# A change to a kernel

A Trainium2 kernel in raw Bass for eight cores. Each change is traced through the code before it is run; then its result is given, and at the end why.

## The inputs

From the reference program:

~~~python
D_MODEL = 1024
BATCH = 8
SEQ = 2048
DEPTH = 1
SSM_WIDTH = D_MODEL // 2
SSM_GROUP = 16
SSM_GROUPS = SSM_WIDTH // SSM_GROUP
SSM_STATE = 64
N_HEADS = 8
HEAD_DIM = 64
ATTN_WIDTH = N_HEADS * HEAD_DIM
KV_DIM = HEAD_DIM
IDX_HEADS = 4
IDX_DIM = 64
INDEX_TOPK = 256
Q_BLOCK = 128
N_BRANCH = 2
D_FF = -(-8 * D_MODEL // (3 * 256)) * 256
RMS_EPS = 1e-6
DT_MIN = 1e-3
DT_MAX = 1e-1
IN_SIZES = (SSM_WIDTH, ATTN_WIDTH, KV_DIM, KV_DIM, IDX_HEADS * IDX_DIM, IDX_DIM, IDX_HEADS, N_BRANCH * D_MODEL)
IN_COLS = sum(IN_SIZES)
IN_SPLITS = tuple(int(s) for s in np.cumsum(IN_SIZES)[:-1])
def setup_inputs(seed: int = 0) -> dict:
    key = jax.random.key(seed)
    ks = jax.random.split(key, 24)
    f32 = jnp.float32
    nrm = lambda k, shape, s: jax.random.normal(k, shape, f32) * s
    gain = lambda k, shape: 1.0 + 0.02 * jax.random.normal(k, shape, f32)
    Ld = DEPTH
    G, N, P = SSM_GROUPS, SSM_STATE, SSM_GROUP
    a_im = jnp.broadcast_to(math.pi * jnp.arange(N, dtype=f32), (Ld, G, N)) + 0.01 * jax.random.normal(ks[4], (Ld, G, N), f32)
    log_dt = jax.random.uniform(ks[5], (Ld, G), f32, math.log(DT_MIN), math.log(DT_MAX))
    return {
        "x": jax.random.normal(ks[0], (BATCH, SEQ, D_MODEL), f32),
        "norm1_g": gain(ks[1], (Ld, D_MODEL)),
        "w_in": nrm(ks[2], (Ld, D_MODEL, IN_COLS), D_MODEL ** -0.5),
        "A_re": -0.5 + 0.01 * jax.random.normal(ks[3], (Ld, G, N), f32),
        "A_im": a_im,
        "log_dt": log_dt,
        "B_re": nrm(ks[6], (Ld, G, N, P), (2 * P) ** -0.5),
        "B_im": nrm(ks[7], (Ld, G, N, P), (2 * P) ** -0.5),
        "C_re": nrm(ks[8], (Ld, G, P, N), (2 * N) ** -0.5),
        "C_im": nrm(ks[9], (Ld, G, P, N), (2 * N) ** -0.5),
        "D_skip": nrm(ks[10], (Ld, SSM_WIDTH), 1.0),
        "w_glu": nrm(ks[11], (Ld, SSM_WIDTH, SSM_WIDTH), SSM_WIDTH ** -0.5),
        "b_glu": nrm(ks[12], (Ld, SSM_WIDTH), 0.01),
        "q_norm_g": gain(ks[13], (Ld, HEAD_DIM)),
        "k_norm_g": gain(ks[14], (Ld, KV_DIM)),
        "idx_k_norm_g": gain(ks[15], (Ld, IDX_DIM)),
        "w_proj_ssm": nrm(ks[16], (Ld, SSM_WIDTH, D_MODEL), SSM_WIDTH ** -0.5),
        "w_proj_attn": nrm(ks[17], (Ld, ATTN_WIDTH, D_MODEL), ATTN_WIDTH ** -0.5),
        "w_out": nrm(ks[18], (Ld, D_MODEL, D_MODEL), D_MODEL ** -0.5),
        "norm2_g": gain(ks[19], (Ld, D_MODEL)),
        "w_ffn_gate": nrm(ks[20], (Ld, D_MODEL, D_FF), D_MODEL ** -0.5),
        "w_ffn_up": nrm(ks[21], (Ld, D_MODEL, D_FF), D_MODEL ** -0.5),
        "w_ffn_down": nrm(ks[22], (Ld, D_FF, D_MODEL), D_FF ** -0.5),
    }
~~~

## The kernel

This version passes the check below. Parts that the changes do not touch are left out, as marked.

~~~python
import math
import numpy as np
import concourse.bass as bass
import concourse.mybir as mybir
from concourse.bass_utils import run_bass_kernel_spmd
# ... lines 6 to 11 stand in the diff
L = 2048
D = 1024
NT = L // 128
DFF = 2816
NFC = DFF // 128
EPS = 1e-6
TM = 16
NM = L // TM
NS = 7
NEG = -30000.0
KSEL = 256
W_SCALE = (4 ** -0.5) * (64 ** -0.5)
class Region:
    def __init__(self, arena, start, end):
        self.arena, self.start, self.end, self.cur = arena, start, end, start
    def take(self, shape, dt):
        n = int(np.prod(shape[1:]))
        esz = 4 if dt in (F32, I32) else 2
        nb = (n * esz + 63) // 64 * 64
        off = self.cur
        self.cur += nb
        assert self.cur <= self.end, ("region overflow", shape, self.cur, self.end)
        v = self.arena[:, off // 2: off // 2 + (n * esz) // 2]
        if dt != BF16:
            v = v.bitcast(dt)
        if len(shape) == 3:
            v = v.rearrange("p (a b) -> p a b", a=shape[1])
        elif len(shape) == 4:
            v = v.rearrange("p (a b c) -> p a b c", a=shape[1], b=shape[2])
        elif len(shape) == 5:
            v = v.rearrange("p (a b c d) -> p a b c d", a=shape[1], b=shape[2], c=shape[3])
        if shape[0] < 128:
            v = v[0:shape[0]]
        return v
class Sig:
    def __init__(self, nc, name, plan):
        self.sem = nc.alloc_semaphore(name)
# ... lines 49 to 51 left out
    def up(self, key=None, n=1):
        self.n += n
        if key is not None:
            self.marks[key] = self.n
        return n
    def at(self, key):
        return self.plan[key] if self.plan is not None else 1
def build_pass(plans):
    nc = bass.Bass("TRN2", target_bir_lowering=False)
    sigs = {}
    def sig(name):
        s = Sig(nc, name, None if plans is None else plans[name])
        sigs[name] = s
        return s
    def din(name, shape):
        return nc.dram_tensor(name, list(shape), F32, kind="ExternalInput").ap()
# ... lines 68 to 92 left out
    arena = nc.alloc_sbuf_tensor("arena", [128, ARENA_BYTES // 2], BF16)
    psall = nc.alloc_psum_tensor("psall", [128, 8 * 512], F32)
    ps = [psall[:, i * 512:(i + 1) * 512] for i in range(8)]
# ... lines 96 to 102 left out
    RD_ = Region(arena, 102400, 130048)
# ... lines 104 to 114 left out
    yaT = ygT
# ... lines 116 to 121 left out
    wsg = RD_.take([128, NT, 4], F32)
    w_in_v = w_in.rearrange("(kc p) n -> p kc n", p=128)
    def tsl(tt):
        return slice(tt * 128, (tt + 1) * 128)
# ... lines 126 to 169 left out
    def phase_ab():
        S = Region(arena, OVER0, SCR1)
# ... lines 172 to 229 left out
        def act(e):
# ... lines 231 to 238 left out
            e.dma_start(out=AI, in_=A_im.rearrange("(st g2) n -> (g2 n) st", g2=2), allow_slow_non_contiguous=True).then_inc(lam_in.sem, 16)
            e.dma_start(out=AR, in_=A_re.rearrange("(st g2) n -> (g2 n) st", g2=2), allow_slow_non_contiguous=True).then_inc(lam_in.sem, 16)
# ... lines 241 to 247 left out
            for tt in range(NT):
# ... lines 249 to 251 left out
                e.activation(out=xnT[:, :, tsl(tt)], in_=psb(6 + tt % 2), func=AF.Copy).then_inc(xt.sem, xt.up(tt))
                if tt % 4 == 3:
                    for ct in range(4):
                        n = tt - 3 + ct
                        e.wait_ge(umm.sem, umm.at(n))
                        e.activation(out=uTp[:, ct, :, 32 * (tt // 4):32 * (tt // 4) + 32], in_=ps[2 + ct].rearrange("p (m j) -> p j m", j=16), func=AF.Copy).then_inc(uev.sem, uev.up(n))
# ... lines 258 to 260 left out
                if tt == 3:
                    e.wait_ge(ct_mm.sem, ct_mm.at("all"))
                    e.activation(out=CTr, in_=ps[0][:, 0:256].rearrange("p (s c) -> p s c", s=16), func=AF.Copy)
                    e.activation(out=CTi, in_=ps[0][:, 256:512].rearrange("p (s c) -> p s c", s=16), func=AF.Copy).then_inc(ac.sem, ac.up("ct"))
# ... lines 265 to 272 left out
        def chain(e):
# ... lines 274 to 285 left out
            e.tensor_tensor(out=EXK, in0=XD.unsqueeze(1).to_broadcast([128, 17, 16]), in1=IOK[:, 0:17].unsqueeze(2).to_broadcast([128, 17, 16]), op=ALU.mult).then_inc(ch.sem, ch.up())
# ... lines 287 to 363 left out
        def dve(e):
# ... lines 365 to 376 left out
            def norm(tt):
                b = tt % 3
                e.wait_ge(sqs.sem, sqs.at(tt))
                e.reciprocal(out=rs1[:, tt:tt + 1], in_=rt1[:, tt:tt + 1]).then_inc(rcp.sem, rcp.up(tt))
# ... lines 381 to 393 left out
        def pool(e):
# ... lines 395 to 404 left out
            e.tensor_copy(out=RHO, in_=RHO1.unsqueeze(2).to_broadcast([128, 16, 128])).then_inc(po.sem, po.up("rho"))
            e.wait_ge(po.sem, po.at("rho"))
            e.memset(RHO[:, :, 0:1], 0.0).then_inc(po.sem, po.up())
        def sp(e):
            e.dma_start(out=xbuf[0], in_=x[tsl(0), :]).then_inc(x_in[0].sem, 16)
            e.dma_start(out=g1b, in_=norm1_g.to_broadcast([128, D])).then_inc(g1_in.sem, 16)
            for tt in range(1, 4):
                e.dma_start(out=xbuf[tt], in_=x[tsl(tt), :]).then_inc(x_in[tt].sem, 16)
            for tt in range(4, NT):
                e.wait_ge(xn.sem, xn.at(tt - 4))
                e.dma_start(out=xbuf[tt % 4], in_=x[tsl(tt), :]).then_inc(x_in[tt % 4].sem, 16)
            for ct in range(4):
                e.wait_ge(uev.sem, uev.at(12 + ct))
                e.dma_start(out=scr_u[tsl(ct)], in_=uTp[:, ct]).then_inc(scr_w.sem, 16)
            e.wait_ge(scr_w.sem, 64)
            for k in range(16):
                i_ = 15 - k
                e.dma_start(out=U2[16 * (k % 8):16 * (k % 8) + 16, k // 8, :, :],
                            in_=bass.AP(scr_u.tensor, i_ * 128, [[2048, 16], [32768, 32], [1, 128]])).then_inc(u2_in.sem, 16)
# ... lines 424 to 429 left out
    def phase_s5():
# ... lines 431 to 447 left out
        di = sig("s5_di")
# ... lines 449 to 465 left out
        def pe(e):
# ... lines 467 to 472 left out
            for hf in range(2):
                e.wait_ge(w_ev.sem, w_ev.at(4 * hf + 3))
                for g in range(16):
                    pr, g2 = (16 * hf + g) // 2, g % 2
                    rows = slice(64 * g2, 64 * g2 + 64)
                    c0 = 2048 * hf + g2 * 1024 + (g // 2) * 128
# ... lines 479 to 482 left out
            for hf in range(2):
                e.wait_ge(k_ev.sem, k_ev.at(hf))
                for g in range(16):
                    pr, g2 = (16 * hf + g) // 2, g % 2
                    rows = slice(64 * g2, 64 * g2 + 64)
                    c0 = 2048 * hf + g2 * 1024 + (g // 2) * 128
# ... lines 489 to 505 left out
            for ct in range(4):
# ... lines 507 to 512 left out
                for g8 in range(8):
# ... lines 514 to 516 left out
                    for hj in range(2):
                        c0 = 2048 * (ct % 2) + g2 * 1024 + (g8 // 2) * 256 + hj * 128
# ... lines 519 to 539 left out
        def act(e):
            for blk in range(8):
                h, ri, ph = blk // 4, blk // 2 % 2, blk % 2
                e.wait_ge(w_tr.sem, w_tr.at(blk))
                e.activation(out=WT[:, h, ri, 8 * ph:8 * ph + 8, :], in_=psb(blk), func=AF.Copy).then_inc(w_ev.sem, w_ev.up(blk))
            for hf in range(2):
                e.wait_ge(m1_mm.sem, m1_mm.at(hf))
                e.activation(out=M01[:, 16 * hf:16 * hf + 16, :].rearrange("p (q g2) t -> p q g2 t", g2=2),
                             in_=psall[:, 2048 * hf:2048 * hf + 2048].rearrange("p (g2 q t) -> p q g2 t", g2=2, q=8), func=AF.Copy).then_inc(m1_ev.sem, m1_ev.up(hf))
            for ct in range(4):
                pv = psall[:, 2048 * (ct % 2):2048 * (ct % 2) + 2048]
# ... lines 551 to 553 left out
                e.activation(out=G1[ct % 2], in_=pv, func=AF.Square).then_inc(g_sq.sem, g_sq.up(ct))
                e.wait_ge(g_in.sem, g_in.at(ct))
                e.activation(out=G1[ct % 2], in_=G1[ct % 2], func=AF.Tanh, scale=GS * GC).then_inc(g_th.sem, g_th.up(ct))
            for oc in range(4):
                e.wait_ge(glu_mm.sem, glu_mm.at(oc))
                pv = psall[:, 2048 * (oc % 2):2048 * (oc % 2) + 2048].rearrange("p (j m) -> p m j", j=16)
                for c4 in range(4):
# ... lines 561 to 565 left out
                    e.activation(out=G1[0][:, csl(c4)].rearrange("p (m j) -> p m j", j=16), in_=pv[:, 32 * c4:32 * c4 + 32, :], func=AF.Tanh, scale=0.25, bias=bglu[:, oc:oc + 1]).then_inc(glu_sg.sem, glu_sg.up((oc, c4)))
        def dve(e):
            e.wait_ge(dp_in.sem, 32)
            e.tensor_scalar(out=bglu, in0=bglu, scalar1=0.5, scalar2=None, op0=ALU.mult).then_inc(bglu_ok.sem, bglu_ok.up("b"))
            e.tensor_tensor(out=DI, in0=ident_f[0:16, 0:16].unsqueeze(1).to_broadcast([16, 32, 16]), in1=Dp.unsqueeze(2).to_broadcast([16, 32, 16]), op=ALU.mult).then_inc(di.sem, di.up("di"))
            e.wait_ge(di.sem, di.at("di"))
            for hf in range(2):
# ... lines 573 to 577 left out
                e.tensor_tensor(out=krv[:, :, :, 0:16], in0=kv[:, :, :, 0:16], in1=DI[:, gs, :].rearrange("p (q g2) t -> p q g2 t", g2=2), op=ALU.add).then_inc(k_ev.sem, k_ev.up(hf))
            for hf in range(2):
                prs = slice(8 * hf, 8 * hf + 8)
                pv = psall[:, 2048 * hf:2048 * hf + 2048].rearrange("p (s r m) -> p s r m", s=8, r=2)
# ... lines 582 to 586 left out
                e.tensor_tensor(out=P1, in0=pv, in1=cn.unsqueeze(2).to_broadcast([128, 8, 2, 128]), op=ALU.mult).then_inc(sc.sem, sc.up())
                e.tensor_tensor(out=P2, in0=pv, in1=sn.unsqueeze(2).to_broadcast([128, 8, 2, 128]), op=ALU.mult).then_inc(sc.sem, sc.up(("rot", hf)))
                e.wait_ge(sc.sem, sc.at(("rot", hf)))
                e.tensor_tensor(out=ROT[:, 0], in0=P1[:, :, 0, :], in1=P2[:, :, 1, :], op=ALU.add).then_inc(sc.sem, sc.up())
                e.tensor_tensor(out=ROT[:, 1], in0=P1[:, :, 1, :], in1=P2[:, :, 0, :], op=ALU.subtract).then_inc(sc.sem, sc.up(("sum", hf)))
                e.wait_ge(sc.sem, sc.at(("sum", hf)))
                for ri in range(2):
                    e.tensor_tensor_scan(out=SCN[:, ri].rearrange("p s m -> p (s m)"), data0=RHO[:, prs, :].rearrange("p s m -> p (s m)"), data1=ROT[:, ri].rearrange("p s m -> p (s m)"), initial=0.0, op0=ALU.mult, op1=ALU.add).then_inc(sc.sem, sc.up(("scan", hf)))
                e.wait_ge(sc.sem, sc.at(("scan", hf)))
                e.tensor_tensor(out=P1v, in0=SCN, in1=cn.unsqueeze(1).to_broadcast([128, 2, 8, 128]), op=ALU.mult).then_inc(sc.sem, sc.up())
                e.tensor_tensor(out=P2v, in0=SCN, in1=sn.unsqueeze(1).to_broadcast([128, 2, 8, 128]), op=ALU.mult).then_inc(sc.sem, sc.up(("back", hf)))
                e.wait_ge(sc.sem, sc.at(("back", hf)))
# ... lines 599 to 601 left out
                e.tensor_tensor(out=Sbf[:, prs, 1, 1:129], in0=P1v[:, 1], in1=P2v[:, 0], op=ALU.add).then_inc(s_ok.sem, s_ok.up(hf))
            for ct in range(4):
                pv = psall[:, 2048 * (ct % 2):2048 * (ct % 2) + 2048]
                e.wait_ge(g_sq.sem, g_sq.at(ct))
                e.scalar_tensor_tensor(out=G1[ct % 2], in0=G1[ct % 2], scalar=1.0 / GC, in1=pv, op0=ALU.add, op1=ALU.mult).then_inc(g_in.sem, g_in.up(ct))
# ... lines 607 to 614 left out
            for n in range(16):
# ... lines 616 to 621 left out
                e.scalar_tensor_tensor(out=ysT[:, oc, csl(c4)].rearrange("p (m j) -> p m j", j=16), in0=G1[0][:, csl(n % 4)].rearrange("p (m j) -> p m j", j=16), scalar=1.0,
                                       in1=ygT[:, oc, :].rearrange("p (j m) -> p m j", j=16)[:, 32 * c4:32 * c4 + 32, :], op0=ALU.add, op1=ALU.mult).then_inc(glu_out.sem, glu_out.up(n))
        def pool(e):
            e.memset(Sbf[:, :, :, 0:1], 0.0).then_inc(z_ok.sem, z_ok.up("sbf"))
            e.memset(M00, 0.0).then_inc(z_ok.sem, z_ok.up("m00"))
            e.wait_ge(sc.sem, sc.at(("back", 1)))
# ... lines 628 to 633 left out
        def sp(e):
            e.wait_ge(z_ok.sem, z_ok.at("m00"))
            e.wait_ge(k_ev.sem, k_ev.at(1))
            for k8 in range(8):
                i8 = 7 - k8
                n = (8 - i8) * 16
                e.dma_start(out=M00[16 * k8:16 * k8 + 16, :, 16 * i8:128], in_=KR[:, :, 0:n]).then_inc(m0_in.sem, 16)
            for ct in range(4):
                e.wait_ge(g_out.sem, g_out.at(ct))
                e.dma_start(out=scr_y[:, :, 8 * ct:8 * ct + 8, :], in_=ygp[:, :, 8 * ct:8 * ct + 8, :]).then_inc(yscr[ct].sem, 16)
                e.wait_ge(yscr[ct].sem, 16)
                for g8 in range(5):
                    for hj in range(2):
                        y_back(e, yg_in, ct, g8, hj)
# ... lines 648 to 656 left out
    def phase_c():
        S = Region(arena, SCR0, SCR1)
# ... lines 659 to 688 left out
        def sp(e):
            e.dma_start(out=gqk, in_=q_norm_g.to_broadcast([128, 64])).then_inc(g_in.sem, 16)
            e.dma_start(out=gkb, in_=k_norm_g.to_broadcast([128, 64])).then_inc(g_in.sem, 16)
            e.dma_start(out=gib, in_=idx_k_norm_g.to_broadcast([128, 64])).then_inc(g_in.sem, 16)
# ... lines 693 to 733 left out
        def act(e):
            def stats(tt):
# ... lines 736 to 749 left out
                e.activation(out=wsg[:, tt, :], in_=ps[pk][:, 448:452], func=AF.Sign).then_inc(cpy.sem, cpy.up(tt))
            stats(0)
            for tt in range(NT):
# ... lines 753 to 755 left out
                e.activation(out=qT2[:, :, tsl(tt)], in_=psb(4 + 2 * (tt % 2))[:, 0:4, :], func=AF.Copy).then_inc(q_ev.sem, q_ev.up(tt))
        def dve(e):
# ... lines 758 to 760 left out
            def norm(tt):
# ... lines 762 to 764 left out
                e.tensor_reduce(out=ssq[:, tt, 0:8], in_=sq.rearrange("p (h d) -> p h d", h=8), axis=AX.X, op=ALU.add).then_inc(red.sem, red.up(tt))
                e.wait_ge(cpy.sem, cpy.at(tt))
                e.scalar_tensor_tensor(out=wab[:, tt, :], in0=ps[pk][:, 448:452], scalar=W_SCALE, in1=wsg[:, tt, :], op0=ALU.mult, op1=ALU.mult).then_inc(rcp.sem, rcp.up(("w", tt)))
                e.reciprocal(out=rsq[:, tt, :], in_=rtq[:, tt, :]).then_inc(rcp.sem, rcp.up(tt))
# ... lines 769 to 771 left out
                e.tensor_tensor(out=qh[b], in0=ps[pq].rearrange("p (h d) -> p h d", h=8),
                                in1=rsq[:, tt, 0:8].unsqueeze(2).to_broadcast([128, 8, 64]), op=ALU.mult).then_inc(nrm.sem, nrm.up(("q", tt)))
                e.scalar_tensor_tensor(out=kk[b][:, 0:2, :], in0=ps[pk][:, 0:64].unsqueeze(1).to_broadcast([128, 2, 64]), scalar=rsq[:, tt, 8:9], in1=gqk.unsqueeze(1).to_broadcast([128, 2, 64]), op0=ALU.mult, op1=ALU.mult)
                e.scalar_tensor_tensor(out=kk[b][:, 2:4, :], in0=ps[pk][:, 384:448].unsqueeze(1).to_broadcast([128, 2, 64]), scalar=rsq[:, tt, 9:10], in1=gib.unsqueeze(1).to_broadcast([128, 2, 64]), op0=ALU.mult, op1=ALU.mult)
                e.tensor_tensor(out=kk[b][:, 4:8, :], in0=ps[pk][:, 128:384].rearrange("p (h d) -> p h d", h=4),
                                in1=wab[:, tt, :].unsqueeze(2).to_broadcast([128, 4, 64]), op=ALU.mult).then_inc(nrm.sem, nrm.up(tt))
            norm(0)
            for tt in range(NT):
                if tt + 1 < NT:
                    norm(tt + 1)
                p5 = 5 + 2 * (tt % 2)
                e.wait_ge(k_tr.sem, k_tr.at(tt))
                e.tensor_copy(out=kT2[:, tsl(tt)], in_=psb(p5)[:, 0, :])
                e.tensor_copy(out=kiT2[:, tsl(tt)], in_=psb(p5)[:, 1, :])
                e.tensor_copy(out=qiT2[:, :, tsl(tt)], in_=psb(p5)[:, 2:4, :]).then_inc(k_ev.sem, k_ev.up(tt))
        with nc.Block() as block:
            block.tensor(pe)
            block.scalar(act)
            block.vector(dve)
            block.gpsimd(pool)
            block.sync(sp)
    def phase_attn():
        S = Region(arena, RD_.cur, SCR1)
        Q = Region(arena, RCm.start + 16384, RCm.end)
        NP = 7
# ... lines 797 to 829 stand in the diff
        ix_ad = sig("at_ix_ad")
        isc_ok = sig("at_isc")
        cd = sig("at_cnt_dve")
        ca = sig("at_cnt_act")
        up = sig("at_update")
        ps_ = sig("at_pool_step")
        tie = sig("at_tie")
        po = sig("at_pool")
        u_ok = sig("at_unsel")
# ... lines 839 to 845 stand in the diff
            todo = [(qt, c0, c1, hp) for qt in sorted(pair[k]) for c0, c1 in chunks(qt) for hp in range(2)]
            p = []
            for i, c in enumerate(todo):
                p.append([("idx",) + c] + ([("add",) + todo[i - 1]] if i else []))
            return p + [[("add",) + todo[-1]]]
        def attn_pieces(tiles):
            p = []
            for i, qt in enumerate(tiles):
                if i == 0:
                    p.append([("s", qt, 0)])
                for kt in range(qt + 1):
                    if kt < qt:
                        p.append([("s", qt, kt + 1), ("pv", qt, kt)])
                    elif i + 1 < len(tiles):
                        p.append([("s", tiles[i + 1], 0), ("pv", qt, kt)])
                    else:
                        p.append([("pv", qt, kt)])
# ... lines 863 to 889 stand in the diff
        o_prev = dict(zip(o_tiles[1:], o_tiles))
        for st in order:
            if st[0] == "idx":
                ix_seq[(st[1], st[2], st[4])] = len(ix_seq)
            elif st[0] == "s":
                s_seq[(st[1], st[2])] = len(s_seq)
        def psS(n):
            return psall[:, (2 + 2 * (n % 2)) * 512:(4 + 2 * (n % 2)) * 512]
        def pe(e):
            for st in order:
                if st[0] == "idx":
                    _, qt, c0, c1, hp = st
                    n = ix_seq[(qt, c0, hp)]
                    if n >= 1:
                        e.wait_ge(ix_re.sem, ix_re.at(n - 1))
                    e.matmul(ps[0][:, 0:c1 - c0], lhsT=qiT2[0:64, hp, tsl(qt)], rhs=kiT2[0:64, c0:c1], start=True, stop=True)
                    e.matmul(ps[1][:, 0:c1 - c0], lhsT=qiT2[64:128, hp, tsl(qt)], rhs=kiT2[64:128, c0:c1], start=True, stop=True).then_inc(ix_mm.sem, ix_mm.up(n))
                elif st[0] == "s":
                    _, qt, kt = st
                    n = s_seq[(qt, kt)]
                    if kt == 0:
                        if qt >= 2:
                            e.wait_ge(u_ok.sem, u_ok.at(qt))
# ... lines 913 to 915 left out
                    if qt >= 2:
                        msk = U[qt][:, tsl(kt)]
                    elif kt == qt:
                        msk = cmask
                    else:
                        msk = None
                    for half in range(2):
                        hr = slice(64 * half, 64 * half + 64)
                        i = e.matmul(o_[:, csl(half)], lhsT=kT2[hr, tsl(kt)], rhs=qT2[hr, :, tsl(qt)], start=True, stop=(msk is None))
                    if msk is not None:
                        for half in range(2):
                            i = e.matmul(o_[:, csl(half)], lhsT=msk, rhs=identN4, start=False, stop=True)
                    i.then_inc(s_mm.sem, s_mm.up(n))
                elif st[0] == "pv":
# ... lines 930 to 936 stand in the diff
        def act(e):
            e.wait_ge(k_ok.sem, k_ok.at("all"))
            for st in order:
                if st[0] == "idx":
                    _, qt, c0, c1, hp = st
# ... lines 942 to 958 stand in the diff
                        bias = cand[b][:, 1:2].bitcast(F32)
                    if ca.n >= 2:
                        e.wait_ge(ca.sem, ca.n - 1)
                    e.activation(out=junk_a[ca.n % 2][:, 0:width(qt)], in_=isc[qt], func=AF.Sign, bias=bias, accum_out=cnt[b][:, 1:2]).then_inc(ca.sem, ca.up((k, j)))
                elif st[0] == "s":
                    _, qt, kt = st
                    n = s_seq[(qt, kt)]
                    e.wait_ge(s_mm.sem, s_mm.at(n))
# ... lines 967 to 972 stand in the diff
            e.memset(TINY, 1.17549435e-38)
            e.memset(FLIP, -(1 << 31)).then_inc(k_ok.sem, k_ok.up("all"))
            e.wait_ge(k_ok.sem, k_ok.at("all"))
            def step(inst, s=ps_, key=None):
                inst.then_inc(s.sem, s.up(key))
                e.wait_ge(s.sem, s.n)
# ... lines 979 to 991 stand in the diff
                        e.wait_ge(ps_.sem, ps_.n)
                        step(e.tensor_scalar(out=sgn[b], in0=sgn[b], scalar1=1.0, scalar2=None, op0=ALU.add))
                        for g in range(2):
                            e.tensor_scalar(out=UPI[b][:, g, :], in0=POW[:, 0:31], scalar1=sgn[b][:, g:g + 1], scalar2=None, op0=ALU.mult).then_inc(ps_.sem, ps_.up())
                            e.tensor_scalar(out=DNF[b][:, g, :], in0=POW[:, 0:31], scalar1=sgn[b][:, g:g + 1], scalar2=-1.0, op0=ALU.mult, op1=ALU.mult).then_inc(ps_.sem, ps_.up())
                        e.wait_ge(ps_.sem, ps_.n)
                        e.tensor_tensor(out=cand[b][:, 0:1], in0=drop[b][:, 0:1], in1=UPI[b][:, 0, 30:31], op=ALU.add).then_inc(up.sem, up.up())
                        step(e.tensor_tensor(out=cand[b][:, 1:2], in0=drop[b][:, 1:2], in1=UPI[b][:, 1, 30:31], op=ALU.subtract), up, (k, 30))
                        step(e.tensor_tensor(out=candx[b], in0=cand[b], in1=UPI[b][:, :, 29], op=ALU.add))
                    else:
                        for g in range(2):
                            e.tensor_scalar(out=drop[b][:, g:g + 1], in0=cnt[b][:, g:g + 1], scalar1=off[g], scalar2=DNF[b][:, g, j:j + 1], op0=ALU.is_lt, op1=ALU.mult).then_inc(ps_.sem, ps_.up())
                        e.wait_ge(ps_.sem, ps_.n)
                        if j > 0:
                            step(e.tensor_tensor(out=cand[b], in0=candx[b], in1=drop[b], op=ALU.add), up, (k, j - 1))
                            if j > 1:
                                step(e.tensor_tensor(out=candx[b], in0=cand[b], in1=UPI[b][:, :, j - 2], op=ALU.add))
                        else:
# ... lines 1010 to 1016 stand in the diff
            e.wait_ge(k_ok.sem, k_ok.at("all"))
            def step(inst, s, key=None):
                inst.then_inc(s.sem, s.up(key))
                e.wait_ge(s.sem, s.n)
            for st in order:
                if st[0] == "add":
                    _, qt, c0, c1, hp = st
                    w = c1 - c0
                    n = ix_seq[(qt, c0, hp)]
                    e.wait_ge(ix_re.sem, ix_re.at(n))
# ... lines 1027 to 1041 stand in the diff
                            e.wait_ge(isc_ok.sem, isc_ok.at(pair[k][g]))
                        thr = 0.0
                    else:
                        e.wait_ge(up.sem, up.at((k, j)))
                        thr = cand[b][:, 0:1].bitcast(F32)
                    if cd.n >= 1:
                        e.wait_ge(cd.sem, cd.n)
# ... lines 1049 to 1055 stand in the diff
                    if k >= 2:
                        e.wait_ge(pv.sem, pv.at(s_seq[(pair[k - 2][g], pair[k - 2][g])]))
                    if g == 1:
                        step(e.tensor_scalar(out=Ti[b][:, 1:2], in0=Ti[b][:, 1:2], scalar1=FLIP, scalar2=None, op0=ALU.bitwise_xor), tie)
                        step(e.tensor_scalar(out=U[qt][:, 0:n], in0=isc[qt], scalar1=Ti[b][:, 1:2].bitcast(F32), scalar2=None, op0=ALU.is_gt, op1=ALU.add, accum_out=gtd[b][:, 0:1]), tie)
                        step(e.tensor_scalar(out=gtd[b][:, 1:2], in0=gtd[b][:, 0:1], scalar1=float(KSEL), scalar2=None, op0=ALU.is_ge), tie)
                        step(e.tensor_tensor(out=di[b][:, 1:2], in0=gtd[b][:, 1:2], in1=sgn[b][:, 1:2], op=ALU.mult), tie, ("d", k))
                        e.wait_ge(po.sem, po.at(k))
                        Tf = Ti[b][:, 1:2].bitcast(F32)
                        step(e.scalar_tensor_tensor(out=gtd[b][:, 0:1], in0=Tf, scalar=sgn[b][:, 1:2], in1=TINY, op0=ALU.mult, op1=ALU.is_ge), tie)
                        step(e.tensor_tensor(out=Tf, in0=Tf, in1=gtd[b][:, 0:1], op=ALU.mult), tie)
                    T = Ti[b][:, g:g + 1].bitcast(F32)
                    step(e.tensor_scalar(out=U[qt][:, 0:n], in0=isc[qt], scalar1=T, scalar2=None, op0=ALU.is_le, op1=ALU.add, accum_out=nn[b][:, g:g + 1]), tie)
                    step(e.tensor_scalar(out=rsel[b][:, g:g + 1], in0=nn[b][:, g:g + 1], scalar1=float(KSEL - n), scalar2=None, op0=ALU.add), tie)
                    for c0 in range(0, n, 1024):
                        c1 = min(n, c0 + 1024)
                        w = c1 - c0
                        step(e.tensor_scalar(out=E[:, 0:w], in0=isc[qt][:, c0:c1], scalar1=T, scalar2=None, op0=ALU.is_equal), tie)
                        step(e.tensor_tensor_scan(out=cum[:, 0:w], data0=E[:, 0:w], data1=E[:, 0:w], initial=0.0 if c0 == 0 else carry[b][:, g:g + 1], op0=ALU.add, op1=ALU.max), tie)
                        if c1 < n:
# ... lines 1076 to 1098 stand in the diff
        Wpa = S.take([128, 4, D], BF16)
        Wg1 = S.take([128, 8, D], BF16)
        Wg2 = S.take([128, 8, D], BF16)
        sg = [S.take([128, 512], F32) for _ in range(4)]
        mm = [S.take([128, 512], F32) for _ in range(4)]
        wpsv = w_proj_ssm.rearrange("(kc p) n -> p kc n", p=128)
        wpav = w_proj_attn.rearrange("(kc p) n -> p kc n", p=128)
        w_in_ok = [sig("m_w_in%d" % oc) for oc in range(8)]
        m_mm = sig("m_mm")
        m_sg = sig("m_sg")
        m_pr = sig("m_pr")
        m_out = sig("m_out")
        def pool(e):
            for oc in range(8):
                o = tsl(oc)
# ... lines 1114 to 1146 left out
        def dve(e):
            for n in range(32):
# ... lines 1149 to 1157 left out
                e.tensor_tensor(out=mergedT[:, oc, csl(tc)], in0=mm[s_], in1=mm[s_ + 1], op=ALU.add).then_inc(m_out.sem, m_out.up(n))
# ... lines 1159 to 1185 left out
    def phase_out():
        S = Region(arena, RA_.start, 139264)
# ... lines 1188 to 1208 left out
        def sp(e):
            e.dma_start(out=g2b, in_=norm2_g.to_broadcast([128, D])).then_inc(g2_in.sem, 16)
            e.dma_start(out=xbuf[0], in_=x[tsl(0), :]).then_inc(x_in[0].sem, 16)
            e.dma_start(out=xbuf[1], in_=x[tsl(1), :]).then_inc(x_in[1].sem, 16)
            for tt in range(NT):
                e.wait_ge(x1_ok.sem, x1_ok.at(tt))
                e.dma_start(out=x1d[tsl(tt), :], in_=x1[tt % 4]).then_inc(x1_out[tt % 4].sem, 16)
                if tt + 2 < NT:
                    e.dma_start(out=xbuf[tt % 2], in_=x[tsl(tt + 2), :]).then_inc(x_in[tt % 2].sem, 16)
            for b in range(4):
                e.wait_ge(x1_out[b].sem, 16 * (NT // 4))
# ... lines 1220 to 1241 left out
        def act(e):
# ... lines 1243 to 1248 left out
            for tt in range(NT):
# ... lines 1250 to 1252 left out
                e.activation(out=xn2T[:, :, tsl(tt)], in_=psb(6 + tt % 2), func=AF.Copy).then_inc(xt.sem, xt.up(tt))
        def dve(e):
            def resid(tt):
# ... lines 1256 to 1261 left out
                e.tensor_tensor(out=x1[tt % 4], in0=psall[:, b * 1024:(b + 1) * 1024], in1=xbuf[b], op=ALU.add).then_inc(x1_ok.sem, x1_ok.up(tt))
            e.wait_ge(g2_in.sem, 16)
            resid(0)
            for tt in range(NT):
# ... lines 1266 to 1269 left out
                e.reciprocal(out=rs2[:, tt:tt + 1], in_=rt2[:, tt:tt + 1]).then_inc(rcp.sem, rcp.up(tt))
# ... lines 1271 to 1280 left out
    def phase_ffn():
# ... lines 1282 to 1301 left out
        def pe(e):
            for half in range(2):
# ... lines 1304 to 1321 left out
                e.wait_ge(h_ok.sem, h_ok.at((half + 1) * NFC * 2 - 1))
                for nh in range(2):
                    e.wait_ge(wd_in[nh].sem, 16)
                    for t8 in range(8):
# ... lines 1326 to 1330 left out
                        i.then_inc(d_mm.sem, d_mm.up((half, nh, t8)))
# ... lines 1332 to 1337 left out
        def dve(e):
            for half in range(2):
# ... lines 1340 to 1346 left out
                for nh in range(2):
                    for t8 in range(8):
                        oi = half * 16 + nh * 8 + t8
                        e.wait_ge(d_mm.sem, d_mm.at((half, nh, t8)))
# ... lines 1351 to 1353 left out
                        e.tensor_tensor(out=obuf[oi % 3], in0=ps[4 + oi % 2], in1=x1b[oi % 4], op=ALU.add).then_inc(o_ok.sem, o_ok.up(oi))
        def sp(e):
            def load_x1(oi):
                half, nh, t8 = oi // 16, oi % 16 // 8, oi % 8
                e.dma_start(out=x1b[oi % 4], in_=x1d[tsl(half * 8 + t8), csl(nh)]).then_inc(x1_in[oi % 4].sem, 16)
            for oi in range(4):
                load_x1(oi)
            for oi in range(32):
                half, nh, t8 = oi // 16, oi % 16 // 8, oi % 8
                e.wait_ge(o_ok.sem, o_ok.at(oi))
                e.dma_start(out=y[tsl(half * 8 + t8), csl(nh)], in_=obuf[oi % 3]).then_inc(y_out[oi % 3].sem, 16)
                if oi + 4 < 32:
                    load_x1(oi + 4)
            e.wait_ge(y_out[0].sem, 16 * 11)
            e.wait_ge(y_out[1].sem, 16 * 11)
            e.wait_ge(y_out[2].sem, 16 * 10)
# ... lines 1370 to 1384 left out
    _, plans = build_pass(None)
    nc, _ = build_pass(plans)
# ... lines 1387 to 1409 left out
~~~

## The check

Each version is built for the chip and then run in the instruction-level simulator with its race detector on. The run must end, and the outputs must be finite and agree with the reference within bounds. A version can fail by a data race, a semaphore race, a deadlock, NaN or inf, wrong values, a read of memory that it has not written, or a refusal by the build. The simulator fills memory that was never written with NaN and refuses most reads of bytes that still belong to an earlier tile. The race detector takes semaphore waits and drains, with what follows from them, as order. Queue order serves between TensorE's matmuls and transposes, except in the row-tile case below; on another engine it does not order a compute instruction's write after an earlier compute instruction's read, whatever the distance. It also counts as data races, when nothing orders them, two engines on one PSUM bank and 32-partition quadrant, reads included; two matmuls from different row tiles of one tiling mode into one bank and quadrant; and two Pool instructions in which different Q7 cores both read or both write the same 16 partitions, the cores being counted from each operand's start partition. A wait on an engine's compute instruction covers its earlier compute instructions. Most reads of SBUF or PSUM bytes last written under another tensor's name are refused, padding included.

## Change 1, to the kernel above

~~~diff
--- before.py
+++ after.py
@@ -6,6 +6,8 @@
 F32 = mybir.dt.float32
 BF16 = mybir.dt.bfloat16
 I32 = mybir.dt.int32
+U8 = mybir.dt.uint8
+I8 = mybir.dt.int8
 AF = mybir.ActivationFunctionType
 ALU = mybir.AluOpType
 AX = mybir.AxisListType
@@ -797,33 +799,40 @@
         pair = [(2 * k + 2, 2 * k + 3) for k in range(NP)]
         def width(qt):
             return 128 * (qt + 1)
+        NF = 3
+        NRR = 2
         slot = []
-        for r in range(3):
-            ks = [k for k in range(NP) if k % 3 == r]
+        for r in range(NF + 1):
+            ks = [k for k in range(NP) if k % (NF + 1) == r]
             slot.append([S.take([128, max(width(pair[k][g]) for k in ks)], F32) for g in range(2)])
-        isc = {pair[k][g]: slot[k % 3][g][:, 0:width(pair[k][g])] for k in range(NP) for g in range(2)}
+        isc = {pair[k][g]: slot[k % (NF + 1)][g][:, 0:width(pair[k][g])] for k in range(NP) for g in range(2)}
         uslot = []
         for r in range(2):
             ks = [k for k in range(NP) if k % 2 == r]
             uslot.append([S.take([128, max(width(pair[k][g]) for k in ks)], BF16) for g in range(2)])
         U = {pair[k][g]: uslot[k % 2][g] for k in range(NP) for g in range(2)}
-        junk_d = S.take([128, width(14)], BF16)
-        junk_a = [S.take([128, width(15)], BF16) for _ in range(2)]
+        junk_d = S.take([128, max(width(p[0]) for p in pair) // 2], BF16).bitcast(U8)
+        junk_a = [S.take([128, max(width(p[1]) for p in pair) // 2], BF16).bitcast(I8) for _ in range(2)]
         E = Q.take([128, 1024], BF16)
         cum = Q.take([128, 1024], F32)
-        rr = [S.take([128, 2, 512], F32) for _ in range(3)]
+        rr = [S.take([128, 2, 512], F32) for _ in range(NRR)]
         PT = [Q.take([128, 1024], BF16) for _ in range(2)]
-        rden = Q.take([128, 512], F32)
+        osb = [Q.take([128, 512], F32) for _ in range(2)]
+        rbc = Q.take([128, 512], F32)
         POW = S.take([128, 32], F32)
         FLIP = S.take([128, 1], I32)
-        cnt, sgn, gtd = [[S.take([128, 2], F32) for _ in range(2)] for _ in range(3)]
-        cand, candx, drop, Ti, di = [[S.take([128, 2], I32) for _ in range(2)] for _ in range(5)]
-        UPI = [S.take([128, 2, 31], I32) for _ in range(2)]
-        DNF = [S.take([128, 2, 31], F32) for _ in range(2)]
-        nn = [S.take([128, 2], F32) for _ in range(2)]
-        rsel = [S.take([128, 2], F32) for _ in range(2)]
-        carry = [S.take([128, 2], F32) for _ in range(2)]
+        cnt, sgn, gtd = [[S.take([128, 2], F32) for _ in range(NF)] for _ in range(3)]
+        cand, candx, drop, Ti, di = [[S.take([128, 2], I32) for _ in range(NF)] for _ in range(5)]
+        UPI = [S.take([128, 2, 31], I32) for _ in range(NF)]
+        DNF = [S.take([128, 2, 31], F32) for _ in range(NF)]
+        nn = [S.take([128, 2], F32) for _ in range(NF)]
+        rsel = [S.take([128, 2], F32) for _ in range(NF)]
+        carry = [S.take([128, 2], F32) for _ in range(NF)]
+        dn = [S.take([128, 8], F32) for _ in range(2)]
+        rc = [S.take([128, 8], F32) for _ in range(2)]
         TINY = S.take([128, 1], F32)
+        den_d = nc.dram_tensor("den_scratch", [NT, 1024], F32).ap()
+        rec_d = nc.dram_tensor("rec_scratch", [NT, 1024], F32).ap()
         k_ok = sig("at_consts")
         ix_mm = sig("at_ix_mm")
         ix_re = sig("at_ix_re")
@@ -839,7 +848,13 @@
         s_mm = sig("at_s_mm")
         ex = sig("at_exp")
         pv = sig("at_pv")
-        oh_ok = sig("at_oh")
+        o_cp = sig("at_o_copy")
+        dn_out = sig("at_dn_out")
+        dn_in = sig("at_dn_in")
+        rc_ok = sig("at_rc")
+        rc_out = sig("at_rc_out")
+        rc_in = sig("at_rc_in")
+        ya_ok = sig("at_ya")
         def chunks(qt):
             return [(c0, min(width(qt), c0 + 512)) for c0 in range(0, width(qt), 512)]
         def idx_pieces(k):
@@ -863,27 +878,49 @@
                 p.append([("o", qt)])
             return p
         order = [s for p in idx_pieces(0) for s in p]
-        for w in range(NP + 1):
+        STAG = 11
+        late = []
+        slots = 0
+        def put(p):
+            for st in p:
+                order.append(st)
+                if st[0] == "o":
+                    late.append((slots + 4, ("or", st[1])))
+                    late.append((slots + 10, ("of", st[1])))
+        def put_late(now):
+            for item in sorted(late):
+                if item[0] <= now:
+                    order.append(item[1])
+                    late.remove(item)
+        for w in range(NP + NF - 1):
             back = []
             if w + 1 < NP:
                 back += idx_pieces(w + 1)
             if w == 0:
                 back += attn_pieces([0, 1])
-            if w >= 2:
-                back += attn_pieces(sorted(pair[w - 2]))
+            if 0 <= w - NF < NP:
+                back += attn_pieces(sorted(pair[w - NF]))
+            rounds = STAG if w < NP + NF - 2 else 32 - STAG * (NF - 1)
+            nslot = rounds * NF
             done = 0
-            for t in range(32):
-                k, j = ((w - 1, 15 - t // 2), (w, 31 - t // 2))[t % 2]
-                if 0 <= k < NP:
-                    order.append(("bit", k, j))
-                want = len(back) * (t + 1) // 32
+            for t in range(nslot):
+                k = w - NF + 1 + t % NF
+                i = t // NF + STAG * (w - k)
+                if 0 <= k < NP and i < 32:
+                    order.append(("bit", k, 31 - i))
+                    if i == 31:
+                        order += [("post", k, 0), ("post", k, 1)]
+                slots += 1
+                put_late(slots)
+                want = len(back) * (t + 1) // nslot
                 for p in back[done:want]:
-                    order += p
+                    put(p)
                 done = want
-            if w >= 1:
-                order += [("post", w - 1, 0), ("post", w - 1, 1)]
         for p in attn_pieces(sorted(pair[NP - 1])):
-            order += p
+            put(p)
+            slots += 1
+            put_late(slots)
+        put_late(slots + 20)
         ix_seq = {}
         s_seq = {}
         o_tiles = [st[1] for st in order if st[0] == "o"]
@@ -930,7 +967,7 @@
                     _, qt, kt = st
                     n = s_seq[(qt, kt)]
                     if kt == 0 and qt in o_prev:
-                        e.wait_ge(oh_ok.sem, oh_ok.at(o_prev[qt]))
+                        e.wait_ge(o_cp.sem, o_cp.at(o_prev[qt]))
                     e.wait_ge(ex.sem, ex.at(n))
                     e.matmul(ps[6], lhsT=vv[:, kt, 64:192], rhs=PT[n % 2][:, 0:512], start=(kt == 0), stop=(kt == qt))
                     e.matmul(ps[7], lhsT=vv[:, kt, 0:128], rhs=PT[n % 2][:, 512:1024], start=(kt == 0), stop=(kt == qt)).then_inc(pv.sem, pv.up(n))
@@ -942,17 +979,17 @@
                     w = c1 - c0
                     n = ix_seq[(qt, c0, hp)]
                     e.wait_ge(ix_mm.sem, ix_mm.at(n))
-                    if n >= 3:
-                        e.wait_ge(ix_ad.sem, ix_ad.at(n - 3))
-                    e.activation(out=rr[n % 3][:, :, 0:w], in_=psall[:, 0:1024].rearrange("p (h c) -> p h c", h=2)[:, :, 0:w], func=AF.Relu).then_inc(ix_re.sem, ix_re.up(n))
+                    if n >= NRR:
+                        e.wait_ge(ix_ad.sem, ix_ad.at(n - NRR))
+                    e.activation(out=rr[n % NRR][:, :, 0:w], in_=psall[:, 0:1024].rearrange("p (h c) -> p h c", h=2)[:, :, 0:w], func=AF.Relu).then_inc(ix_re.sem, ix_re.up(n))
                 elif st[0] == "bit":
                     _, k, j = st
-                    b = k % 2
+                    b = k % NF
                     qt = pair[k][1]
                     if j == 31:
                         e.wait_ge(isc_ok.sem, isc_ok.at(qt))
-                        if k >= 2:
-                            e.wait_ge(up.sem, up.at(("fin", k - 2)))
+                        if k >= NF:
+                            e.wait_ge(up.sem, up.at(("fin", k - NF)))
                         bias = 0.0
                     else:
                         e.wait_ge(up.sem, up.at((k, j)))
@@ -967,6 +1004,15 @@
                     if n >= 2:
                         e.wait_ge(pv.sem, pv.at(n - 2))
                     e.activation(out=PT[n % 2], in_=psS(n), func=AF.Exp, scale=0.125).then_inc(ex.sem, ex.up(n))
+                elif st[0] == "o":
+                    qt = st[1]
+                    e.wait_ge(pv.sem, pv.at(s_seq[(qt, qt)]))
+                    if qt in o_prev:
+                        e.wait_ge(ya_ok.sem, ya_ok.at(o_prev[qt]))
+                        e.wait_ge(dn_out.sem, 32 * o_tiles.index(qt))
+                    for half in range(2):
+                        i = e.activation(out=osb[half], in_=ps[6 + half], func=AF.Copy)
+                    i.then_inc(o_cp.sem, o_cp.up(qt))
         def pool(e):
             for j in range(31):
                 e.memset(POW[:, j:j + 1], float(1 << j))
@@ -979,13 +1025,13 @@
             for st in order:
                 if st[0] == "bit":
                     _, k, j = st
-                    b = k % 2
+                    b = k % NF
                     off = (float(KSEL), float(2 * KSEL - width(pair[k][1])))
                     e.wait_ge(cd.sem, cd.at((k, j)))
                     e.wait_ge(ca.sem, ca.at((k, j)))
                     if j == 31:
-                        if k >= 2:
-                            e.wait_ge(u_ok.sem, u_ok.at(pair[k - 2][1]))
+                        if k >= NF:
+                            e.wait_ge(u_ok.sem, u_ok.at(pair[k - NF][1]))
                         for g in range(2):
                             e.tensor_scalar(out=drop[b][:, g:g + 1], in0=cnt[b][:, g:g + 1], scalar1=off[g], scalar2=-1.0, op0=ALU.is_lt, op1=ALU.mult).then_inc(ps_.sem, ps_.up())
                             e.tensor_scalar(out=sgn[b][:, g:g + 1], in0=cnt[b][:, g:g + 1], scalar1=off[g], scalar2=-2.0, op0=ALU.is_lt, op1=ALU.mult).then_inc(ps_.sem, ps_.up())
@@ -1010,7 +1056,7 @@
                             step(e.tensor_tensor(out=Ti[b], in0=cand[b], in1=drop[b], op=ALU.add), up, ("fin", k))
                 elif st[0] == "post" and st[2] == 1:
                     k = st[1]
-                    b = k % 2
+                    b = k % NF
                     e.wait_ge(tie.sem, tie.at(("d", k)))
                     e.tensor_tensor(out=Ti[b][:, 1:2], in0=Ti[b][:, 1:2], in1=di[b][:, 1:2], op=ALU.add).then_inc(po.sem, po.up(k))
         def dve(e):
@@ -1027,15 +1073,15 @@
                     for h2 in range(2):
                         h = 2 * hp + h2
                         if h == 0:
-                            i = e.tensor_scalar(out=isc[qt][:, c0:c1], in0=rr[n % 3][:, h2, 0:w], scalar1=wsg[:, qt, 0:1], scalar2=None, op0=ALU.mult)
+                            i = e.tensor_scalar(out=isc[qt][:, c0:c1], in0=rr[n % NRR][:, h2, 0:w], scalar1=wsg[:, qt, 0:1], scalar2=None, op0=ALU.mult)
                         else:
-                            i = e.scalar_tensor_tensor(out=isc[qt][:, c0:c1], in0=rr[n % 3][:, h2, 0:w], scalar=wsg[:, qt, h:h + 1], in1=isc[qt][:, c0:c1], op0=ALU.mult, op1=ALU.add)
+                            i = e.scalar_tensor_tensor(out=isc[qt][:, c0:c1], in0=rr[n % NRR][:, h2, 0:w], scalar=wsg[:, qt, h:h + 1], in1=isc[qt][:, c0:c1], op0=ALU.mult, op1=ALU.add)
                         step(i, ix_ad, n if h2 == 1 else None)
                     if c1 == width(qt) and hp == 1:
                         e.tensor_tensor(out=isc[qt][:, tsl(qt)], in0=isc[qt][:, tsl(qt)], in1=cneg, op=ALU.add).then_inc(isc_ok.sem, isc_ok.up(qt))
                 elif st[0] == "bit":
                     _, k, j = st
-                    b = k % 2
+                    b = k % NF
                     qt = pair[k][0]
                     if j == 31:
                         for g in range(2):
@@ -1049,7 +1095,7 @@
                     e.tensor_scalar(out=junk_d[:, 0:width(qt)], in0=isc[qt], scalar1=thr, scalar2=None, op0=ALU.is_ge, op1=ALU.add, accum_out=cnt[b][:, 0:1]).then_inc(cd.sem, cd.up((k, j)))
                 elif st[0] == "post":
                     _, k, g = st
-                    b = k % 2
+                    b = k % NF
                     qt = pair[k][g]
                     n = width(qt)
                     e.wait_ge(up.sem, up.at(("fin", k)))
@@ -1076,23 +1122,44 @@
                             step(e.tensor_copy(out=carry[b][:, g:g + 1], in_=cum[:, w - 1:w]), tie)
                         step(e.scalar_tensor_tensor(out=E[:, 0:w], in0=cum[:, 0:w], scalar=rsel[b][:, g:g + 1], in1=E[:, 0:w], op0=ALU.is_le, op1=ALU.mult), tie)
                         step(e.tensor_tensor(out=U[qt][:, c0:c1], in0=U[qt][:, c0:c1], in1=E[:, 0:w], op=ALU.subtract), u_ok, qt)
-                elif st[0] == "o":
+                elif st[0] == "or":
                     qt = st[1]
-                    e.wait_ge(pv.sem, pv.at(s_seq[(qt, qt)]))
-                    if qt in o_prev:
-                        e.wait_ge(oh_ok.sem, oh_ok.at(o_prev[qt]))
-                    e.reciprocal(out=rden[0:64], in_=ps[6][64:128]).then_inc(oh_ok.sem, oh_ok.up())
-                    e.reciprocal(out=rden[64:128], in_=ps[7][0:64]).then_inc(oh_ok.sem, oh_ok.up(("r", qt)))
-                    e.wait_ge(oh_ok.sem, oh_ok.at(("r", qt)))
+                    m = o_tiles.index(qt)
+                    e.wait_ge(dn_in.sem, 16 * (m + 1))
+                    if m >= 2:
+                        e.wait_ge(rc_out.sem, 16 * (m - 1))
+                    e.reciprocal(out=rc[m % 2], in_=dn[m % 2]).then_inc(rc_ok.sem, rc_ok.up(qt))
+                elif st[0] == "of":
+                    qt = st[1]
+                    m = o_tiles.index(qt)
+                    e.wait_ge(rc_in.sem, 32 * (m + 1))
+                    e.wait_ge(o_cp.sem, o_cp.at(qt))
                     for half in range(2):
                         hr = slice(64 * half, 64 * half + 64)
-                        i = e.tensor_tensor(out=yaT[hr, :, tsl(qt)], in0=ps[6 + half][hr].rearrange("p (c q) -> p c q", c=4), in1=rden[hr].rearrange("p (c q) -> p c q", c=4), op=ALU.mult)
-                    i.then_inc(oh_ok.sem, oh_ok.up(qt))
+                        i = e.tensor_tensor(out=yaT[hr, :, tsl(qt)], in0=osb[half][hr].rearrange("p (c q) -> p c q", c=4), in1=rbc[hr].rearrange("p (c q) -> p c q", c=4), op=ALU.mult)
+                    i.then_inc(ya_ok.sem, ya_ok.up(qt))
+        def sp(e):
+            for m, qt in enumerate(o_tiles):
+                e.wait_ge(o_cp.sem, o_cp.at(qt))
+                e.dma_start(out=den_d[qt:qt + 1, 0:512], in_=osb[0][64:65, :]).then_inc(dn_out.sem, 16)
+                e.dma_start(out=den_d[qt:qt + 1, 512:1024], in_=osb[1][0:1, :]).then_inc(dn_out.sem, 16)
+                e.wait_ge(dn_out.sem, 32 * (m + 1))
+                if m >= 2:
+                    e.wait_ge(rc_ok.sem, rc_ok.at(o_tiles[m - 2]))
+                e.dma_start(out=dn[m % 2], in_=den_d[qt].rearrange("(p j) -> p j", j=8)).then_inc(dn_in.sem, 16)
+                e.wait_ge(rc_ok.sem, rc_ok.at(qt))
+                e.dma_start(out=rec_d[qt].rearrange("(p j) -> p j", j=8), in_=rc[m % 2]).then_inc(rc_out.sem, 16)
+                e.wait_ge(rc_out.sem, 16 * (m + 1))
+                if m >= 1:
+                    e.wait_ge(ya_ok.sem, ya_ok.at(o_tiles[m - 1]))
+                for half in range(2):
+                    e.dma_start(out=rbc[64 * half:64 * half + 64, :], in_=rec_d[qt:qt + 1, 512 * half:512 * half + 512].to_broadcast([64, 512])).then_inc(rc_in.sem, 16)
         with nc.Block() as block:
             block.tensor(pe)
             block.scalar(act)
             block.vector(dve)
             block.gpsimd(pool)
+            block.sync(sp)
     def phase_merge():
         S = Region(arena, RD_.start, SCR1)
         Wps = S.take([128, 4, D], BF16)
~~~

### Trace

1. The diff, in order.
 - Line 6: adds dtypes `U8` and `I8`.
 - Line 797: `NF = 3`, `NRR = 2`; `isc` goes to 4 slots, `junk_d`/`junk_a` to 1-byte types, `rr` to 2; `rden` is replaced by `osb` and `rbc`; per-pair statistics go to 3 copies; adds `dn`, `rc`, `den_d`, `rec_d`.
 - Line 839: `oh_ok` is replaced by `o_cp`, `dn_out`, `dn_in`, `rc_ok`, `rc_out`, `rc_in`, `ya_ok`.
 - Line 863: new builder of `order`, with three staggered pairs, and delayed `("or", qt)` at slot +4 and `("of", qt)` at slot +10.
 - Line 930: PE's first `pv` of a tile waits on `o_cp`.
 - ACT: `b = k % NF`, `rr` by `NRR`, and a new `"o"` step that copies banks 6 and 7 into `osb`.
 - Pool: indices by `NF`.
 - DVE: indices by `NF` and `NRR`; `"o"` becomes `"or"` and `"of"`.
 - New `sp`, which carries denominators through DRAM.

2. Space. S: the `isc` slots go from 41472 to 51200 bytes (+9728), the junk tiles from 12032 to 6016 (-6016), `rr` loses 4096, and third copies and `dn`/`rc` add about 1472. The net is about +1088. Q: 2048 + 4096 + 4096 + 6144 = 16384, up from 12288. The bounds of `RCm`, `SCR1` and `RD_.cur` are in left-out lines, so no total can be formed.

3. Bit coverage. `i = t // NF + STAG * (w - k)`: a pair has i = 0..10 in window k, 11..21 in k+1, and 22..31 in k+2 (i = 32 is skipped). The last window, w = 8, has 10 rounds, so pair 6 ends at i = 31. Each j from 31 to 0 appears once, and the posts follow j = 0.

4. Could `isc` be rewritten while it is still read? `idx_pieces(w+1)` in window w uses slot (w+1) % 4, last held by pair w-3, whose posts ended in window w-1. DVE's post waited on `up.at(("fin", k))`, which follows Pool's waits on the last `ca` and `cd`; DVE's own reads there go through `step`. That closes it. `U` alternates by k % 2: post k, in window k+2, waits for `pv` of pair k-2, whose attention is in window k+1, earlier in `order`. Closed.

5. The statistics by b = k % 3. ACT's j = 31 waits for `("fin", k - NF)`; Pool's waits for `u_ok.at(pair[k - NF][1])`, posted in window k-1. Both precede the new use.

6. The DRAM path, m = 0: `o_cp` at qt 0, two DMAs raise `dn_out` to 32, the load raises `dn_in` to 16, DVE's `"or"` raises `rc_ok`, the store raises `rc_out` to 16, and two loads raise `rc_in` to 32. Full counts are awaited at each step, as the Trainium skill's DMA page requires. `den_d` and `rec_d` rows are indexed by qt and written before they are read. A denominator sits at partition 64 of `osb[0]` and partition 0 of `osb[1]`, matching the removed `ps[6][64:128]` and `ps[7][0:64]`. Closed.

7. Now the cross-engine order. ACT's `"o"` has `if qt in o_prev: e.wait_ge(ya_ok.sem, ya_ok.at(o_prev[qt]))`. `ya_ok` rises only in DVE's `"of"`, placed 10 slots after the earlier tile's `"o"`. If two `"o"` steps are closer than 10 slots, ACT stands at the second while DVE must still pass everything listed before that `"of"`. Does any of that need ACT work listed later?

8. Window 0: `back` is 9 idx pieces and 6 attention pieces, 15 over 33 slots. `("o", 0)` is index 11, put at slot 27; `("o", 1)` is index 14, at slot 33. `("of", 0)` is due at slot 37. DVE between them has bit (0, 20) at slot 35 and bit (1, 31) at slot 36. Bit (0, 20) needs `up` from Pool's (0, 21), whose ACT part is before `("o", 1)`; bit (1, 31) needs `isc_ok`, also earlier. Slot 37 has k = -1, and its idx piece is put after `put_late`. It passes narrowly.

9. Window 3: 13 idx pieces and 10 attention pieces, 23 over 33. `("o", 2)` is index 17, at relative slot 26; `("o", 3)` is at 33; `("of", 2)` falls at 36, slot 3 of window 4. Window 4 has 31 pieces (17 + 14): at its slot 1 `31 // 33` is 0, at slot 2 `62 // 33` is 1. Only `[idx0]` precedes `("of", 2)`, which is PE and ACT work. The bits in slots 1 to 3 are (2, 9), (3, 20), (4, 31), whose predecessors lie in window 3. It closes again.

10. Window 4: idx pieces 0..16, then `[s 4 0]` at 17, kt pieces 18..22, `("o", 4)` at 23, kt pieces for tile 5 at 24..29, `("o", 5)` at 30. `want = 31 * (t + 1) // 33` reaches 24 first at slot 26 (806 // 33) and 31 only at slot 33. So `("of", 4)` is due at relative slot 36, slot 3 of window 5.
 Window 5: `idx_pieces(6)` is for tiles 14 and 15, four chunks each, two halves, 16 + 1 = 17 pieces. `attn_pieces([6, 7])` is 1 + 8 + 9 = 18. The total is 35 over 33 slots. Slot 1: `35 // 33` = 1, putting `[("idx", 14, 0, 512, 0)]`. Slot 2: `70 // 33` = 2, putting the second idx together with `("add", 14, 0, 512, 0)`. Slot 3: `put_late` emits `("of", 4)`.

11. The order is therefore `("o", 5)`, idx0, idx1, add0, `("of", 4)`, with bits between.
 - ACT at `("o", 5)`: `o_prev[5]` is 4, so it waits `ya_ok.at(4)`. It has not reached idx0's Relu, which is what increments `ix_re` for it.
 - DVE at add0: `e.wait_ge(ix_re.sem, ix_re.at(n))` with that same n. It cannot reach `("of", 4)`, which increments `ya_ok` for tile 4.
 Each engine takes its list in program order, so no timing breaks this cycle. The needed values are exact marks, and no other step raises either semaphore to them: `ya_ok` rises only in `"of"`, and `ix_re` only in ACT's idx Relu.

12. Remaining places. ACT's 1-byte junk outputs are in SBUF, and Sign gives -1, 0, 1, which fit int8. `osb` reuse waits on `dn_out` and `ya_ok`; the `rbc` reload waits on `ya_ok` of m-1. PE's `pv` wait on `o_cp` points to an earlier step. None of these stops the run before window 5.

13. Weighing: space has no printed total and cannot decide. The ACT/DVE cycle at tile 5 is certain on every schedule, and no earlier fault was found. The forecast is a hang: ACT waits for `ya_ok` of tile 4 while DVE waits for the `ix_re` mark of tile 14's first chunk.

Verdict before the run: it deadlocks (chance of passing: 4 in 100).

### Result

The version deadlocked.

~~~text
DeadlockException: Deadlock detected!
simulate(): machine quiescent with 5 timeline(s) still parked — deadlock:
  Core 0: ACT waits for DVE, DVE waits for ACT.
  Core 0: ACT is stuck at I-4820 (EventSemaphore, just before kernel.py:1014): at_ya (Sem203) is 4 and must be >= 5. DVE I-6426 (TensorTensor, kernel.py:1139) would add 1, but comes 12 instructions after I-6414, where DVE is stuck; 11 more instructions would add to it.
  Core 0: DVE is stuck at I-6414 (EventSemaphore, just before kernel.py:1076): at_ix_re (Sem184) is 60 and must be >= 61. ACT I-4829 (Activation, kernel.py:984) would add 1, but comes 9 instructions after I-4820, where ACT is stuck; 15 more instructions would add to it.
  Core 0: SP is stuck at I-9273 (EventSemaphore, just before kernel.py:1144): at_o_copy (Sem197) is 5 and must be >= 6. ACT I-4823 (Activation, kernel.py:1014) would add 1, but comes 3 instructions after I-4820, where ACT is stuck; 10 more instructions would add to it.
  Core 0: PE is stuck at I-3182 (EventSemaphore, just before kernel.py:942): at_ix_re (Sem184) is 60 and must be >= 61. ACT I-4829 (Activation, kernel.py:984) would add 1, but comes 9 instructions after I-4820, where ACT is stuck; 15 more instructions would add to it.
  Core 0: PL is stuck at I-8346 (EventSemaphore, just before kernel.py:1049): at_cnt_act (Sem188) is 129 and must be >= 130. ACT I-4826 (Activation, kernel.py:999) would add 1, but comes 6 instructions after I-4820, where ACT is stuck; 94 more instructions would add to it.
~~~

## Trying a fix

Steps 10 and 11 found this. ACT is parked at `("o", 5)` with `at_ya` at 4, needing tile 4's mark 5; DVE is parked at tile 14's first `add` with `at_ix_re` at 60, needing 61. SP, PE and Pool wait on ACT. A tile's `("of", ...)` must precede the next `("o", ...)`.

~~~diff
--- before.py
+++ after.py
@@ -884,4 +884,6 @@
         def put(p):
             for st in p:
+                if st[0] == "o":
+                    put_late(slots + 10)
                 order.append(st)
                 if st[0] == "o":
~~~

Entries pending at an `"o"` are due at most at `slots + 10`, so the earlier tile's `"or"` and `"of"` are listed first, in that order. ACT's `ya_ok` wait then points backward, as do the printed waits of SP, PE, Pool and DVE. No bytes or buffers change. The risk is a race, a type problem or a wrong value after tile 5 that the hang hid; the printed lines show none. Chance of passing: 88 in 100.

The patched version passed the check.

The run confirms that listing the earlier tile's `("or", ...)` and `("of", ...)` before the next `"o"` removes the cycle, and it shows none of the hidden faults that the forecast feared. It does not cover a chip, where the patched version was not run. This cures the fault and keeps the staggered pairs and the DRAM path. It shortens the 10-slot delay of `"of"` where the next `"o"` lies closer: to 6 slots for tile 0, 7 for tiles 2 and 4, and 8 for tile 6. No 4-slot delay is cut.

## Why change 1 failed

The rule that decides is that each engine follows its own stream, so no cycle forms among PE, ACT, DVE and Pool when what every one of their waits waits for stands earlier in the one `order` that they share. Change 1 broke this by giving ACT an `"o"` step and delaying DVE's `"of"`. A wait that points forward is not yet a cycle: those at `("o", 1)` and `("o", 3)` point forward and passed. At `("o", 5)` DVE had to pass tile 14's first `add` before `("of", 4)`, and that `add` needs the Relu that ACT has listed after its wait.

The first kernel had no ACT `"o"` step: DVE itself did the division and raised `oh_ok`. A chip would hang too (not run): the Trainium skill's hang page lists unsatisfiable semaphore waits as a cause.

The trace in hindsight. Steps 10 and 11 decided it, and they hold: the slots recount to 806 // 33 = 24, 35 // 33 = 1, 70 // 33 = 2, and the due slot 36. `at_ya` at 4 also confirms that tiles 0 to 3 got through, as steps 8 and 9 found. Step 2 left the space total open because bounds are not printed; the result settles it, since the kernel was built. The pass of the patched version agrees with step 12, which found nothing else to stop the run before window 5, and shows no second fault after it.

To carry over. When a change gives one engine a wait on a step that a schedule builder delays on another engine, list the shared order between the two steps and check that the second engine meets nothing there that needs, directly or through a third engine, work the first engine has listed after its wait.
